# A change to a kernel

A Trainium2 kernel in raw Bass. Each change is traced through the code before it is run; then its result is given, and at the end why.

## The inputs

From the reference program:

~~~python
D_MODEL = 2048
BATCH = 1
SEQ = 512
DEPTH = 1
MIX_W = D_MODEL
POOL_W = MIX_W // 4
POOL_WINDOWS = (2, 4, 8, 16)
POOL_GROUP = POOL_W // len(POOL_WINDOWS)
GLA_W = MIX_W // 4
GLA_HEADS = 4
GLA_DV = GLA_W // GLA_HEADS
GLA_DK = GLA_DV // 2
GLA_RANK = 16
GLA_GATE_NORM = 16.0
GLA_CHUNK = 64
NSA_W = MIX_W // 2
NSA_HEAD_DIM = 64
NSA_HEADS = NSA_W // NSA_HEAD_DIM
NSA_GROUPS = 4
NSA_KV_W = NSA_GROUPS * NSA_HEAD_DIM
CMP_BLOCK = 32
CMP_STRIDE = 16
CMP_HIDDEN = 256
SLC_BLOCK = 64
N_SELECT = 16
WINDOW = 512
NSA_QBLOCK = 32
FORCE_BONUS = 100.0
FFN_HIDDEN = -(-8 * D_MODEL // (3 * 256)) * 256
EPS = 1e-6
IN_SIZES = (
    POOL_W,
    GLA_HEADS * GLA_DK,
    GLA_HEADS * GLA_DK,
    GLA_W,
    GLA_W,
    GLA_RANK,
    NSA_W,
    NSA_KV_W, NSA_KV_W,
    NSA_KV_W, NSA_KV_W,
    NSA_KV_W, NSA_KV_W,
    NSA_HEADS * 3,
)
IN_W = sum(IN_SIZES)
kernel_name = 'hybrid_pool_gla_nsa_block'
_drawn_inputs = setup_inputs
def setup_inputs(seed: int = 0) -> dict:
    key = jax.random.key(seed)
    ks = jax.random.split(key, 20)
    f32 = jnp.float32
    nrm = lambda k, shape, scale: jax.random.normal(k, shape, f32) * scale
    L, D = DEPTH, D_MODEL
    return {
        'x': nrm(ks[0], (BATCH, SEQ, D), 1.0),
        'c': nrm(ks[1], (BATCH, D), 1.0),
        'norm_mix_gain': 1.0 + nrm(ks[2], (L, D), 0.05),
        'norm_ffn_gain': 1.0 + nrm(ks[3], (L, D), 0.05),
        'w_mod': nrm(ks[4], (L, D, 6 * D), 0.5 * D ** -0.5),
        'b_mod': nrm(ks[5], (L, 6 * D), 0.02),
        'w_in': nrm(ks[6], (L, D, IN_W), D ** -0.5),
        'w_out': nrm(ks[7], (L, MIX_W, D), MIX_W ** -0.5),
        'pool_w': nrm(ks[8], (L, len(POOL_WINDOWS), POOL_GROUP, POOL_GROUP), POOL_GROUP ** -0.5),
        'pool_scale': 1.0 + nrm(ks[9], (L, POOL_W), 0.1),
        'gla_w_gk_up': nrm(ks[10], (L, GLA_RANK, GLA_HEADS * GLA_DK), GLA_RANK ** -0.5),
        'gla_b_gk': nrm(ks[11], (L, GLA_HEADS * GLA_DK), 0.02),
        'gla_norm_gain': 1.0 + nrm(ks[12], (L, GLA_DV), 0.05),
        'nsa_q_gain': 1.0 + nrm(ks[13], (L, NSA_HEAD_DIM), 0.05),
        'nsa_k_gain': 1.0 + nrm(ks[14], (L, 3, NSA_HEAD_DIM), 0.05),
        'nsa_cmp_pos': nrm(ks[15], (L, 2, CMP_BLOCK, NSA_HEAD_DIM), 0.02),
        'nsa_cmp_w1': nrm(ks[16], (L, 2, CMP_BLOCK * NSA_HEAD_DIM, CMP_HIDDEN), (CMP_BLOCK * NSA_HEAD_DIM) ** -0.5),
        'nsa_cmp_w2': nrm(ks[17], (L, 2, CMP_HIDDEN, NSA_HEAD_DIM), CMP_HIDDEN ** -0.5),
        'w_ffn_in': nrm(ks[18], (L, D, 2 * FFN_HIDDEN), D ** -0.5),
        'w_ffn_out': nrm(ks[19], (L, FFN_HIDDEN, D), FFN_HIDDEN ** -0.5),
    }
def setup_inputs(seed=0):
    import zlib
    import numpy as np
    out = dict(_drawn_inputs(seed))
    spreads = {}
    factors = {'norm_mix_gain': 4.135,
     'norm_ffn_gain': 3.877,
     'pool_scale': 4.072,
     'gla_w_gk_up': 3.573,
     'gla_b_gk': 38.889,
     'gla_norm_gain': 8.0,
     'nsa_q_gain': 8.0,
     'nsa_k_gain': 8.0,
     'nsa_cmp_pos': 34.26}
    for name, (base, spread) in spreads.items():
        noise = np.random.default_rng([zlib.crc32(name.encode()), seed]).standard_normal(out[name].shape)
        drawn = base * np.exp(spread * noise) if base else spread * noise
        out[name] = jnp.asarray(drawn.astype(out[name].dtype))
    for name, factor in factors.items():
        out[name] = (out[name] * factor).astype(out[name].dtype)
    return out
~~~

## The kernel

This version passes the check below. Parts that the changes do not touch are left out, as marked.

~~~python
from contextlib import ExitStack
import numpy as np
import concourse.bass as bass
from concourse import mybir
P = 128
D = 2048
S = 512
T = S // P
KD = D // P
U = 512
FFN = -(-8 * D // (3 * 256)) * 256
FG = FFN // (4 * P)
H, G, DH = 16, 4, 64
R = H // G
NCMP = 32
CST = 16
LH = 4
LEVELS = (64, 32, 16, 8, 4, 2, 1)
# ... lines 19 to 32 stand in the diff
ACT = mybir.ActivationFunctionType
AX = mybir.AxisListType
class Chain:
    def __init__(self, eng, sem):
        self.eng, self.sem, self.n, self.off = eng, sem, 0, 0
    def __call__(self, ins):
        self.n += 1
        ins.then_inc(self.sem, 1)
        self.eng.wait_ge(self.sem, self.off + self.n)
    def enter(self, i, per):
        self.start, self.per, self.off = self.n, per, i * per
    def leave(self, count):
        assert self.n - self.start == self.per, (self.n - self.start, self.per)
        self.n, self.off = self.start + count * self.per, 0
def layer_kernel(nc, xt, wstream, mstream, vecs, rows, tabs, cmp_tab, up, pool_w, w1, w2, out):
    with ExitStack() as ctx:
        def sem(name):
            return ctx.enter_context(nc.semaphore(name))
        place = [16512]
        def at(name, shape, dt=F32, offset=None):
            size = int(np.prod(shape[1:])) * 4
            if offset is None:
                offset = place[0]
                place[0] += -(-size // 32) * 32
            assert offset + size <= 229344, name
            return nc.alloc_sbuf_tensor_at(name, shape, dt, offset=offset)
        raw = at("raw", [P, RAW, U])
        whi = at("whi", [P, SPLIT, U], F32R)
        wlo = at("wlo", [P, SPLIT, U], F32R)
        ident = at("ident", [P, P])
        ones = at("ones", [P, P])
        vec = at("vec", [P, V_END])
        cact = at("cact", [P, KD])
        modc = at("modc", [P, 96])
        acol = at("acol", [P, KD])
        ss = at("ss", [P, 16])
        rstd = at("rstd", [P, 16])
        pbase = place[0]
        KB = 1024
        xs_base = pbase + 56 * KB
# ... lines 73 to 82 left out
        xs = at("xs", [P, 2, G, 544], F32, xs_base)
# ... lines 84 to 97 left out
        hmH = at("hmH", [P, KD, S], F32R, abase)
        hmL = at("hmL", [P, KD, S], F32R, abase + KD * S * 4)
        xT = at("xT", [P, KD, S], F32, pbase)
        xsq = at("xsq", [P, 2, S], F32, pbase + KD * S * 4)
# ... lines 102 to 108 stand in the diff
        qd[1], kd[1] = at("qd1", [P, 2, S]), at("kd1", [P, 2, S])
        gsq = at("gsq", [P, T, S], F32, pbase + 32 * KB)
        poolD = at("poolD", [P, 4, S], F32, pbase + 24 * KB)
        place[0] = pbase + 40 * KB
# ... lines 113 to 153 left out
        huL = at("huL", [P, 4, S], F32R, pbase + 4 * (KD * S + 4 * S))
        x1sq = at("x1sq", [P, 2, S], F32, tab_base)
        fvar = at("fvar", [P, S], F32, tab_base + 4 * 2 * S)
        gsil = at("gsil", [P, 2, S], F32, tab_base + 4 * 3 * S)
        hfull = at("hfull", [P, 2, S], F32, tab_base + 4 * 5 * S)
# ... lines 159 to 164 stand in the diff
        x_landed, small_landed = [sem(f"x_landed{i}") for i in range(4)], sem("small_landed")
        act_own, dve_own = sem("act_own"), sem("dve_own")
        sq_ready, sq_summed, var_ready, std_ready = sem("sq_ready"), sem("sq_summed"), sem("var_ready"), sem("std_ready")
        xn_ready = sem("xn_ready")
        cact_ready = sem("cact_ready")
        mod_used, mod_summed, hm_ready = sem("mod_used"), sem("mod_summed"), sem("hm_ready")
        mod_pe, mod_read, hm_full, hm_hi = (sem(n) for n in ("mod_pe", "mod_read", "hm_full", "hm_hi"))
        gla_const, nsa_const, dist_landed = sem("gla_const"), sem("nsa_const"), sem("dist_landed")
# ... lines 173 to 177 left out
        o_squared, o_copied, g_silu = sem("o_squared"), sem("o_copied"), sem("g_silu")
        pool_pe, pool_act = sem("pool_pe"), sem("pool_act")
        xs_shift, bd_zeroed, c_saved, c_gt, c_hid, c_hsaved, c_out, c_dve, c_act = (
            sem(n) for n in ("xs_shift", "bd_zeroed", "c_saved", "c_gt", "c_hid", "c_hsaved", "c_out", "c_dve", "c_act"))
        qk_var, qk_std, qk_norm = (sem(n) for n in ("qk_var", "qk_std", "qk_norm"))
        n_qk, n_tr, n_trs = sem("n_qk"), sem("n_tr"), sem("n_trs")
        s_psum, s_saved, p_ready, pt_psum, pt_saved, pv_done = (sem(n) for n in (
            "s_psum", "s_saved", "p_ready", "pt_psum", "pt_saved", "pv_done"))
        cs_psum, cs_ready, cp_ready, cpt_psum, cpt_saved, cpv_done, o_saved = (sem(n) for n in (
            "cs_psum", "cs_ready", "cp_ready", "cpt_psum", "cpt_saved", "cpv_done", "o_saved"))
        m_psum, m_hi, m_lo, mixed = sem("m_psum"), sem("m_hi"), sem("m_lo"), sem("mixed")
        x1_landed, x1_ready, x1_sq, x1_summed, u_ready, f_var, f_std, f_v, f_hi, f_ready = (sem(n) for n in (
            "x1_landed", "x1_ready", "x1_sq", "x1_summed", "u_ready", "f_var", "f_std", "f_v", "f_hi", "f_ready"))
        gate_done, gate_saved, up_saved, h_hi, h_lo, y_done, y_added = (sem(n) for n in (
# ... lines 192 to 198 stand in the diff
                if wait:
                    sp.wait_ge(unit_ready, 2 * j - 6)
                sp.dma_start(raw[:, 2 * slot:2 * slot + 2, :].rearrange("p a b -> p (a b)"),
                             wstream[bass.ds(j * P, P), :]).then_inc(raw_landed[slot], 16)
            def load_mod(m, slot, wait=True, shared=False):
                if wait:
                    sp.wait_ge(mod_used, m - 3)
                    if shared:
                        sp.wait_ge(mod_pe, m - 3)
                sp.dma_start(modw[:, slot, :], mstream[bass.ds(m * P, P), :]).then_inc(mod_landed[slot], 16)
            sp.dma_start(vec[:, :], vecs).then_inc(small_landed, 16)
            sp.dma_start(ident[:, :], tabs[:, 0:P]).then_inc(small_landed, 16)
            sp.dma_start(ones[:, :], tabs[:, P:2 * P]).then_inc(small_landed, 16)
# ... lines 212 to 227 stand in the diff
            with sp.Fori(0, 4) as i:
                for s in range(4):
                    load_units(4 * i + 58 + s, (s + 2) % 4)
                    load_mod(8 * i + 64 + 2 * s, 2 * s % 4)
# ... lines 232 to 258 left out
        def _(pool):
            def low_parts(first, stop):
                with pool.Fori(first, stop) as i:
                    for r in range(8):
                        s = r % SPLIT
                        pool.wait_ge(unit_hi, 8 * i + r + 1)
                        nc.gpsimd.tensor_tensor(wlo[:, s, :], raw[:, r, :], whi[:, s, :].bitcast(F32),
                                                ALU.subtract).then_inc(unit_ready, 1)
            TT = nc.gpsimd.tensor_tensor
            def low_part(u):
# ... lines 269 to 275 stand in the diff
                q_gain = row[:, R_QG:R_QG + DH].unsqueeze(1).to_broadcast([P, T * R, DH])
                TT(qn[:, :, :].rearrange("p t (r d) -> p (t r) d", d=DH),
                   q_tok[:, bass.ds(g, 1), :, :].rearrange("p g t (r d) -> p (g t r) d", d=DH), q_gain, ALU.mult)
# ... lines 279 to 296 left out
        def used(u):
            return u + SPLIT
        @block.tensor
        def _(pe):
            def passes(acc, xa, xb, wa, wb, x_stationary, first, last):
                for n, (xo, wo) in enumerate(((xa, wa), (xb, wa), (xa, wb))):
                    lhs, rhs = (xo, wo) if x_stationary else (wo, xo)
                    ins = nc.tensor.matmul(acc, lhs, rhs, start=first and n == 0, stop=last and n == 2)
                return ins
            def token_block(u0, xH, xL, nk, bank, free, after, shifted):
                for k in range(nk):
                    s = k % SPLIT
                    pe.wait_ge(unit_ready, u0 + (k + 1))
                    for t in range(T):
# ... lines 311 to 317 stand in the diff
                        if t == T - 1:
                            ins.then_inc(unit_used, 1)
# ... lines 320 to 356 stand in the diff
                nc.tensor.matmul(ps[:, 0, :], ones[:, :], xsq[:, k % 2, :], start=k == 0,
                                 stop=k == KD - 1).then_inc(sq_summed, 1)
            def square_pair(d):
                sum_squares(2 * d)
                sum_squares(2 * d + 1)
# ... lines 362 to 369 stand in the diff
                for j in range(4):
# ... lines 371 to 390 stand in the diff
                ins.then_inc(pe_gla, 1)
# ... lines 392 to 475 left out
            def beside(n):
                if n == 0:
                    gate_inputs()
                elif n < 5:
                    level_part(0, n - 1)
                elif 10 <= n < 38:
                    level_part(1 + (n - 10) // 4, (n - 10) % 4)
                elif n == 39:
                    decayed_keys()
                elif 40 <= n < 44:
                    linear_attention(n - 40)
                elif 48 <= n < 52:
                    pool_windows(n - 48)
                elif 52 <= n < 56:
                    pool_mix(n - 52)
                elif 66 <= n < 74:
                    compress(0, 2 * (n - 66))
                elif n == 75:
                    pe.wait_ge(c_hsaved, 1)
                    pe.wait_ge(w2_landed, 16)
                    for m in range(2):
                        ins = nc.tensor.matmul(ps[:, 6, 0:DH], hid[:, m, :], w2s[:, 0, m, :], start=m == 0, stop=m == 1)
                    ins.then_inc(c_out, 1)
                elif n == 78:
                    pe.wait_ge(c_dve, 1)
                    nc.tensor.transpose(ps[:, 7, 0:P], kcn[:, :, :].rearrange("p a b -> p (a b)"),
                                        ident[:, :]).then_inc(c_out, 1)
                elif 79 <= n < 87:
                    compress(1, 2 * (n - 79))
                elif 88 <= n < 92:
                    g = n - 88
                    pe.wait_ge(c_act, g + 1)
                    pe.wait_ge(c_dve, 2)
                    for m in range(2):
                        ins = nc.tensor.matmul(ps[:, 6 + g % 2, 0:DH], hrep[:, m, :], w2s[:, 1, m, :],
                                               start=m == 0, stop=m == 1)
                    ins.then_inc(c_out, 1)
                elif n in (100, 106, 112, 118):
                    if n == 100:
# ... lines 515 to 526 stand in the diff
            NU = len(units)
            with pe.Fori(0, G) as g:
# ... lines 529 to 673 left out
        def _(act):
            A = nc.scalar.activation
            def split(rounds, first, stop):
                for k in range(first, stop):
                    if k % 2 == 0:
                        act.wait_ge(raw_landed[k % 8 // 2], 16 * rounds + 16 * (k // 8 + 1))
                    act.wait_ge(unit_used, 8 * rounds + (k + 1))
                    A(whi[:, k % SPLIT, :], raw[:, k % 8, :], ACT.Copy).then_inc(unit_hi, 1)
            act.wait_ge(small_landed, 48)
            A(cact[:, :], vec[:, V_C:V_C + KD], ACT.Silu).then_inc(cact_ready, 1)
            for k in range(KD):
# ... lines 685 to 687 left out
                    act.wait_ge(sq_summed, k - 1)
# ... lines 689 to 733 stand in the diff
                    ins = A(q_tok[:, 2 * (i - 6):2 * (i - 5), t, :], ps[:, t, :].rearrange("p (g d) -> p g d", g=2),
                            ACT.Copy)
                ins.then_inc(proj_saved, 1)
# ... lines 737 to 745 left out
            def beside(n):
# ... lines 747 to 776 left out
                elif n == 46:
                    act.wait_ge(var_ready, 2)
                    A(rstd[:, :], ss[:, :], ACT.Sqrt).then_inc(std_ready, 1)
                elif 48 <= n < 52:
# ... lines 781 to 786 stand in the diff
                    act.wait_ge(pool_pe, 5 + g)
                    A(poolT[:, g, :], ps[:, 4 + g, :], ACT.Copy,
                      scale=vec[:, V_PSC + g:V_PSC + g + 1]).then_inc(pool_act, 1)
# ... lines 790 to 815 left out
                elif n == 102:
                    act.wait_ge(qk_var, 1)
                    A(rk[:, :, :], rk[:, :, :], ACT.Sqrt).then_inc(qk_std, 1)
                elif n == 120:
# ... lines 820 to 834 stand in the diff
            act.wait_ge(qk_var, 3)
            A(rq[:, 1, :], rq[:, 1, :], ACT.Sqrt).then_inc(qk_std, 1)
            units = [(t, r, b) for t in range(T) for r in range(R) for b in range(2)]
            with act.Fori(0, G) as g:
                act.wait_ge(kz_zeroed, 1)
                for a in range(2):
                    half = slice(a * 64, (a + 1) * 64)
# ... lines 842 to 845 left out
                for b in range(2):
                    act.wait_ge(n_tr, 4 * g + b + 3)
                    for a in range(2):
                        half = slice(a * 64, (a + 1) * 64)
# ... lines 850 to 879 left out
            for k in range(KD):
                if k < 4:
                    src = poolT[:, k, :]
                else:
                    act.wait_ge(m_psum, k - 3)
                    src = ps[:, 4 + k % 4, :]
# ... lines 886 to 950 left out
        def _(dve):
            own = Chain(dve, dve_own)
            V = nc.vector
            V.memset(rstd[:, :], 0.0).then_inc(unit_used, SPLIT)
            V.memset(macc[:, :], 0.0).then_inc(mod_read, 1)
            dve.wait_ge(mod_read, 1)
# ... lines 957 to 963 stand in the diff
                ins = V.scalar_tensor_tensor(out=macc[:, :], in0=src, scalar=scal, in1=macc[:, :],
                                             op0=ALU.mult, op1=ALU.add)
                if e == 0:
                    own(ins)
                else:
                    ins.then_inc(mod_used, 1)
                    dve.wait_ge(mod_used, 8 * q + (d + 1))
            def add_mod(q):
# ... lines 972 to 1025 stand in the diff
                                vec[:, bass.ds(V_B + 32 + 4 * (q - 8), 4)], ALU.add).then_inc(mod_read, 1)
                dve.wait_ge(mod_read, q + 2)
# ... lines 1028 to 1076 left out
            def copies(l):
                for t in range(T):
                    dve.wait_ge(lev_att, 4 * l + t + 1)
                    mask = gmask[:, l:l + 1, :].bitcast(U32).to_broadcast([P, LH, P])
                    src = ps[:, 4 + t, :].rearrange("p (h i) -> p h i", h=LH)
# ... lines 1082 to 1126 left out
            dve.wait_ge(std_ready, 2)
            own(V.reciprocal(rstd[:, :], rstd[:, :]))
            dve.wait_ge(o_copied, T)
            for t in range(T):
                o = v_tok[:, t, :].rearrange("p (h d) -> p h d", h=LH)
                own(V.tensor_tensor(o, o, rstd[:, 4 * t:4 * t + 4].unsqueeze(2).to_broadcast([P, LH, P]), ALU.mult))
                own(V.tensor_tensor(o, o, row[:, R_GLA:R_GLA + P].unsqueeze(1).to_broadcast([P, LH, P]), ALU.mult))
                dve.wait_ge(g_silu, t + 1)
# ... lines 1135 to 1144 stand in the diff
            dve.wait_ge(dve_gla, 6)
            for v in range(2):
                if v:
                    dve.wait_ge(c_hid, 1)
                for i in range(16):
                    src = xs[:, v, :, 2 * i:2 * i + 512].rearrange("p g (n s) -> p g n s", s=CST)[:, :, :, 0]
                    V.tensor_scalar(gt[:, i, :].rearrange("p (g n) -> p g n", g=G), src,
                                    vec[:, V_POS + 16 * v + i:V_POS + 16 * v + i + 1], None, ALU.add).then_inc(c_gt, 1)
# ... lines 1153 to 1340 left out
def shape_tables():
# ... lines 1342 to 1344 left out
    for w in POOL_WINDOWS:
        inside = (s_ <= t_) & (s_ > t_ - w)
        own = (s_ == t_).astype(np.float32)
# ... lines 1348 to 1359 left out
    cmp_tab = bias.reshape(T, P, H * NCMP).transpose(1, 0, 2).reshape(P, T * H * NCMP)
    return tabs, slopes, np.ascontiguousarray(cmp_tab)
def lay_out(a):
    w_in, w_out, w_f, w_y = a["w_in"][0], a["w_out"][0], a["w_ffn_in"][0], a["w_ffn_out"][0]
# ... lines 1364 to 1377 stand in the diff
    gate = [column_tile(w_f, c) for c in range(4 * FG)]
    up = [column_tile(w_f, 4 * FG + c) for c in range(4 * FG)]
    def down(g):
        return np.concatenate([column_tile(w_y[4 * P * g:4 * P * (g + 1)], d) for d in range(KD)])
# ... lines 1382 to 1388 left out
    parts.append(down(FG - 1))
# ... lines 1390 to 1404 stand in the diff
        "xt": a["x"][0].T.reshape(KD, P, S).transpose(1, 0, 2).reshape(P, KD * S), "wstream": stream, "mstream": mstream, "vecs": vecs, "rows": rows,
        "tabs": tabs, "cmp_tab": cmp_tab,
        "up": a["gla_w_gk_up"][0], "pool_w": a["pool_w"][0].transpose(1, 0, 2).reshape(P, 4 * P),
        "w1": a["nsa_cmp_w1"][0].reshape(2, KD, P, 2 * P).transpose(0, 2, 1, 3).reshape(2, P, KD * 2 * P),
# ... lines 1409 to 1421 left out
~~~

## The check

Each version is built for the chip and then run in the instruction-level simulator with its race detector on. The run must end, and the outputs must be finite and agree with the reference within bounds. A version can fail by a data race, a semaphore race, a deadlock, NaN or inf, wrong values, a read of memory that it has not written, or a refusal by the build. The simulator fills memory that was never written with NaN and refuses most reads of bytes that still belong to an earlier tile.

## Change 1, to the kernel above

~~~diff
--- before.py
+++ after.py
@@ -19,14 +19,14 @@
 POOL_WINDOWS = (2, 4, 8, 16)
 EPS = 1e-6
 FAR = 1e30
-UNITS_IN = 16 + 4 + 8 * KD
+UNITS_IN = 28 + 7 * KD + 8
 UNITS_OUT = 4 * KD
 UNITS_FFN = 2 * KD + 16
 UNITS = UNITS_IN + UNITS_OUT + FG * UNITS_FFN
 RAW = 8
 SPLIT = 4
 V_C, V_GMIX, V_GFFN, V_B, V_GKB, V_PSC, V_SLOPE, V_POS, V_END = 0, 16, 32, 48, 144, 146, 150, 166, 198
-M_SHA, M_SCA, M_GA, M_SCF, M_SHF, M_GF = 0, 16, 32, 48, 64, 80
+M_GA, M_SCF, M_SHF, M_GF = 32, 48, 64, 80
 R_QG, R_KG, R_GLA, R_END = 0, 64, 256, 384
 F32, F32R, U32 = mybir.dt.float32, mybir.dt.float32r, mybir.dt.uint32
 ALU = mybir.AluOpType
@@ -102,7 +102,10 @@
         xvar = at("xvar", [P, S], F32, pbase + (KD + 2) * S * 4)
         xrstd = at("xrstd", [P, S], F32, pbase + (KD + 3) * S * 4)
         modw = at("modw", [P, 4, 2 * U], F32, qk_base)
+        modx = at("modx", [P, 4, 2 * U], F32, xs_base)
         macc = at("macc", [P, U], F32, lg_base)
+        pacc = [at(f"pacc{i}", [P, U], F32, pbase + (40 + 2 * i) * KB) for i in range(2)]
+        pacc2 = [at(f"pacc2{i}", [P, U // 2], F32, pbase + (44 + i) * KB) for i in range(2)]
         place[0] = pbase + 24 * KB
         qd, kd = [None, None], [None, None]
         qd[0], kd[0] = at("qd0", [P, 2, S]), at("kd0", [P, 2, S])
@@ -159,6 +162,8 @@
         ps = ctx.enter_context(nc.psum_tensor("ps", [P, 8, U], F32))
         raw_landed = [sem(f"raw_landed{i}") for i in range(4)]
         mod_landed = [sem(f"mod_landed{i}") for i in range(4)]
+        pre_landed = [sem(f"pre_landed{i}") for i in range(8)]
+        mod_scaled, mod_pool, kc_saved = (sem(n) for n in ("mod_scaled", "mod_pool", "kc_saved"))
         unit_hi, unit_ready, unit_used = sem("unit_hi"), sem("unit_ready"), sem("unit_used")
         dve_steps = sem("dve_steps")
         tile_done, proj_saved = sem("tile_done"), sem("proj_saved")
@@ -192,7 +197,16 @@
             "gate_done", "gate_saved", "up_saved", "h_hi", "h_lo", "y_done", "y_added"))
         stored, kz_zeroed = sem("stored"), sem("kz_zeroed")
         block = ctx.enter_context(nc.Block())
-        U_LG, U_N, U_OUT, U_FFN = 16, 20, UNITS_IN, UNITS_IN + UNITS_OUT
+        U_N, U_OUT, U_FFN = 28, UNITS_IN, UNITS_IN + UNITS_OUT
+        def block_units(i):
+            return 8 if i == 3 else KD
+        def block_start(i):
+            return U_N + KD * i - (8 if i > 3 else 0)
+        def tiles_before(i):
+            return 4 + 3 * i - (2 if i > 3 else 0)
+        UNIT_STEPS = (4, 6, 7, 9, 10, 12, 13)
+        def pre_tile(m):
+            return modw[:, m % 8, :] if m % 8 < 4 else modx[:, m % 8 - 4, :]
         @block.sync
         def _(sp):
             def load_units(j, slot, wait=True):
@@ -212,16 +226,25 @@
             for n in range(4):
                 sp.dma_start(xT[:, 4 * n:4 * n + 4, :].rearrange("p a b -> p (a b)"),
                              xt[:, 4 * n * S:(4 * n + 4) * S]).then_inc(x_landed[n], 16)
-            for m in range(4):
-                load_mod(m, m, wait=False)
+            def load_pre(m):
+                if m >= 8:
+                    sp.wait_ge(mod_used, m - 7)
+                    sp.wait_ge(mod_pe, m - 7)
+                    sp.wait_ge(mod_pool, m - 7)
+                sp.dma_start(pre_tile(m), mstream[m * P:(m + 1) * P, :]).then_inc(pre_landed[m % 8], 16)
+            for m in range(8):
+                load_pre(m)
             for j in range(4):
                 load_units(j, j, wait=False)
-            with sp.Fori(1, 16) as i:
+            for m in range(8, 64):
+                load_pre(m)
+                if m in (20, 24, 34, 38, 41, 44, 47, 50, 53, 57, 61):
+                    j = 4 + (20, 24, 34, 38, 41, 44, 47, 50, 53, 57, 61).index(m)
+                    load_units(j, j % 4)
+            load_units(15, 3)
+            with sp.Fori(0, 10) as i:
                 for s in range(4):
-                    load_mod(4 * i + s, s, shared=True)
-            with sp.Fori(0, 13) as i:
-                for s in range(4):
-                    load_units(4 * i + 4 + s, s)
+                    load_units(4 * i + 16 + s, s)
             load_units(56, 0)
             load_units(57, 1)
             sp.wait_ge(c_hid, 2)
@@ -269,7 +292,27 @@
                 pool.wait_ge(unit_hi, u + 1)
                 TT(wlo[:, u % SPLIT, :], raw[:, u % 8, :], whi[:, u % SPLIT, :].bitcast(F32),
                    ALU.subtract).then_inc(unit_ready, 1)
-            low_parts(0, U_OUT // 8)
+            def add_scaled(m):
+                q, d = m // 8, m % 8
+                if d == 0 and q >= 2:
+                    pool.wait_ge(mod_summed, q - 1)
+                pool.wait_ge(mod_scaled, m + 1)
+                src = pre_tile(m)[:, U // 2:U]
+                if d == 0:
+                    ins = nc.gpsimd.tensor_copy(pacc2[q % 2][:, :], src)
+                else:
+                    pool.wait_ge(mod_pool, m)
+                    ins = TT(pacc2[q % 2][:, :], pacc2[q % 2][:, :], src, ALU.add)
+                ins.then_inc(mod_pool, 1)
+            for u in range(4):
+                low_part(u)
+            for m in range(64):
+                add_scaled(m)
+                if m >= 16 and (m % 16) in UNIT_STEPS:
+                    low_part(4 + 7 * (m // 16 - 1) + UNIT_STEPS.index(m % 16))
+            for u in range(25, 32):
+                low_part(u)
+            low_parts(4, U_OUT // 8)
             for u in range(U_OUT // 8 * 8, U_OUT):
                 low_part(u)
             def gains(g):
@@ -311,7 +354,7 @@
                         if k == 0:
                             pe.wait_ge(*free(t))
                             if shifted:
-                                pe.wait_ge(xs_shift, t + 1)
+                                pe.wait_ge(xs_shift, 3 + min(t, 1))
                         tok = slice(t * P, (t + 1) * P)
                         ins = passes(ps[:, bank + t, :], xH[:, k, tok], xL[:, k, tok], whi[:, s, :], wlo[:, s, :],
                                      True, k == 0, k == nk - 1)
@@ -320,37 +363,45 @@
                         elif k == nk - 1:
                             ins.then_inc(tile_done, 1)
                     after(k)
-            def column_block(u0, xH, xL, free, x_ready, bank, after=None):
-                for k in range(KD):
-                    s = k % SPLIT
-                    pe.wait_ge(unit_ready, u0 + (k + 1))
-                    pe.wait_ge(*x_ready(k))
-                    for c in range(4):
-                        if k == 0:
-                            pe.wait_ge(*free(c))
-                        col = slice(c * P, (c + 1) * P)
-                        ins = passes(ps[:, bank + c, :], xH[:, k, :], xL[:, k, :], whi[:, s, col], wlo[:, s, col],
-                                     False, k == 0, k == KD - 1)
-                        if c == 3:
-                            ins.then_inc(unit_used, 1)
-                        elif k == KD - 1:
-                            ins.then_inc(tile_done, 1)
-                    if after is not None:
-                        after(k)
+            def value_block(u0, after):
+                for j in range(8):
+                    s = j % SPLIT
+                    pe.wait_ge(unit_ready, u0 + (j + 1))
+                    for kk in range(2):
+                        k = 2 * j + kk
+                        for c in range(2):
+                            if k == 0:
+                                pe.wait_ge(proj_saved, 12 + c + 1)
+                            col = slice((2 * kk + c) * P, (2 * kk + c + 1) * P)
+                            ins = passes(ps[:, c, :], hmH[:, k, :], hmL[:, k, :], whi[:, s, col], wlo[:, s, col],
+                                         False, k == 0, k == KD - 1)
+                            if k == KD - 1 and c == 0:
+                                ins.then_inc(tile_done, 1)
+                    ins.then_inc(unit_used, 1)
+                    after(2 * j)
+                    after(2 * j + 1)
             def modulate(q, beside=None):
-                pe.wait_ge(mod_read, q + 1)
+                acc = ps[:, 7, 4 * (q % 2):4 * (q % 2) + 4]
+                if q:
+                    pe.wait_ge(mod_read, q + 1)
                 for d in range(8):
-                    pe.wait_ge(mod_landed[d % 4], 32 * q + 16 * (d // 4 + 1))
+                    m = 8 * q + d
+                    pe.wait_ge(pre_landed[m % 8], 16 * (m // 8 + 1))
                     for j in range(2):
-                        ins = nc.tensor.matmul(ps[:, 4 + j, 0:1], modw[:, d % 4, j * P:(j + 1) * P],
-                                               cact[:, 2 * d:2 * d + 1], start=d == 0, stop=False)
+                        ins = nc.tensor.matmul(acc[:, j:j + 1], pre_tile(m)[:, j * P:(j + 1) * P],
+                                               cact[:, 2 * d:2 * d + 1], start=d == 0 and j == 0, stop=False,
+                                               skip_group_check=True)
                     ins.then_inc(mod_pe, 1)
                     if beside is not None:
                         beside(d)
                 pe.wait_ge(mod_used, 8 * q + 8)
                 for j in range(4):
-                    ins = nc.tensor.matmul(ps[:, 4 + j, 0:1], macc[:, j * P:(j + 1) * P], ones[:, 0:1],
-                                           start=j >= 2, stop=True)
+                    nc.tensor.matmul(acc[:, j:j + 1], pacc[q % 2][:, j * P:(j + 1) * P], ones[:, 0:1], start=False,
+                                     stop=j < 2, skip_group_check=True)
+                pe.wait_ge(mod_pool, 8 * q + 8)
+                for j in range(2):
+                    ins = nc.tensor.matmul(acc[:, 2 + j:3 + j], pacc2[q % 2][:, j * P:(j + 1) * P], ones[:, 0:1],
+                                           start=False, stop=True, skip_group_check=True)
                 ins.then_inc(mod_summed, 1)
             def sum_squares(k):
                 pe.wait_ge(sq_ready, k + 1)
@@ -362,8 +413,44 @@
             pe.wait_ge(small_landed, 48)
             pe.wait_ge(cact_ready, 1)
             modulate(0, square_pair)
-            with pe.Fori(1, 8) as i:
-                modulate(i)
+            def first_unit(u):
+                kq, i, s = u // 7, u % 7, u % SPLIT
+                pe.wait_ge(unit_ready, u + 1)
+                if u == 0:
+                    pe.wait_ge(var_ready, 1)
+                if i < 4:
+                    k = 4 * kq + i
+                    pe.wait_ge(hm_ready, k + 1)
+                    for c in range(4):
+                        col = slice(c * P, (c + 1) * P)
+                        ins = passes(ps[:, c, :], hmH[:, k, :], hmL[:, k, :], whi[:, s, col], wlo[:, s, col],
+                                     False, k == 0, k == KD - 1)
+                        if k == KD - 1 and c < 3:
+                            ins.then_inc(tile_done, 1)
+                elif i == 4:
+                    for k in range(4 * kq, 4 * kq + 4):
+                        col = slice((k % 4) * 64, (k % 4) * 64 + 64)
+                        ins = passes(ps[0:64, 4, :], hmH[:, k, :], hmL[:, k, :], whi[:, s, col], wlo[:, s, col],
+                                     False, k == 0, k == KD - 1)
+                else:
+                    for kk in range(2):
+                        k = 4 * kq + 2 * (i - 5) + kk
+                        for c in range(2):
+                            col = slice((2 * kk + c) * P, (2 * kk + c + 1) * P)
+                            ins = passes(ps[:, 5 + c, :], hmH[:, k, :], hmL[:, k, :], whi[:, s, col], wlo[:, s, col],
+                                         False, k == 0, k == KD - 1)
+                            if k == KD - 1 and c == 0:
+                                ins.then_inc(tile_done, 1)
+                ins.then_inc(unit_used, 1)
+            modulate(1)
+            for kq in range(1, 4):
+                for half in range(2):
+                    def at_step(d):
+                        if 8 * half + d in UNIT_STEPS:
+                            first_unit(7 * (kq - 1) + UNIT_STEPS.index(8 * half + d))
+                    modulate(2 * kq + half, at_step)
+            for u in range(21, 28):
+                first_unit(u)
             def sum_columns(q, bank):
                 pe.wait_ge(mod_used, 8 * q + 8)
                 pe.wait_ge(mod_read, q + 1)
@@ -371,20 +458,13 @@
                     ins = nc.tensor.matmul(ps[:, bank, j:j + 1], macc[:, j * P:(j + 1) * P], ones[:, 0:1],
                                            start=True, stop=True)
                 ins.then_inc(mod_summed, 1)
-            pe.wait_ge(mod_read, 9)
-            column_block(0, hmH, hmL, lambda c: (var_ready, 1), lambda k: (hm_ready, k + 1), 0)
-            for k in range(KD):
-                if k % 4 == 0:
-                    pe.wait_ge(unit_ready, U_LG + k // 4 + 1)
-                col = slice((k % 4) * 64, (k % 4) * 64 + 64)
-                ins = passes(ps[0:64, 4, :], hmH[:, k, :], hmL[:, k, :], whi[:, k // 4, col], wlo[:, k // 4, col],
-                             False, k == 0, k == KD - 1)
-                if k % 4 == 3:
-                    ins.then_inc(unit_used, 1)
             def gate_inputs():
                 pe.wait_ge(gla_const, 16 * 5)
                 pe.wait_ge(act_gla, 1)
                 pe.wait_ge(proj_saved, 4)
+                pe.wait_ge(kc_saved, 2)
+                pe.wait_ge(xs_shift, 2)
+                pe.wait_ge(mod_read, 9)
                 for f in range(2):
                     ins = nc.tensor.matmul(ps[:, 4 + f, :], upw[0:16, f * P:(f + 1) * P], lgT[0:16, :], start=True,
                                            stop=True)
@@ -515,12 +595,10 @@
                         pe.wait_ge(c_saved, 1)
                     sum_columns(8 + (n - 100) // 6, 7)
             for i in range(8):
-                u0 = U_N + KD * i
                 if i == 3:
-                    column_block(u0, hmH, hmL, lambda c: (proj_saved, 4 * i + c + 1), lambda k: (hm_ready, KD), 0,
-                                 after=lambda k: beside(KD * i + k))
+                    value_block(block_start(3), lambda k: beside(KD * 3 + k))
                 else:
-                    token_block(u0, hmH, hmL, KD, 0, lambda t: (proj_saved, 4 * i + t + 1),
+                    token_block(block_start(i), hmH, hmL, KD, 0, lambda t: (proj_saved, 20 if i == 4 and t else 4 * i + t + 1),
                                 after=lambda k: beside(KD * i + k), shifted=i == 4)
             pe.wait_ge(c_saved, 1)
             units = [(t, r, b) for t in range(T) for r in range(R) for b in range(2)]
@@ -689,45 +767,65 @@
                 A(xsq[:, k % 2, :], xT[:, k, :], ACT.Square).then_inc(sq_ready, 1)
             act.wait_ge(var_ready, 1)
             A(xrstd[:, :], xvar[:, :], ACT.Sqrt).then_inc(std_ready, 1)
+            def scale_rows(m):
+                act.wait_ge(pre_landed[m % 8], 16 * (m // 8 + 1))
+                part = pre_tile(m)[:, U // 2:U]
+                A(part, part, ACT.Copy, scale=cact[:, 2 * (m % 8):2 * (m % 8) + 1]).then_inc(mod_scaled, 1)
+            def hm_high(k):
+                act.wait_ge(hm_full, k + 1)
+                A(hmH[:, k, :], xT[:, k, :], ACT.Copy).then_inc(hm_hi, 1)
+            act.wait_ge(cact_ready, 1)
+            split(0, 0, 4)
+            for m in range(64):
+                scale_rows(m)
+                if m >= 16 and 2 <= m % 16 < 6:
+                    hm_high(4 * (m // 16 - 1) + m % 16 - 2)
+                if m >= 16 and (m % 16) in UNIT_STEPS:
+                    u = 4 + 7 * (m // 16 - 1) + UNIT_STEPS.index(m % 16)
+                    split(0, u, u + 1)
+            for k in range(12, 16):
+                hm_high(k)
             for dst, src in ((ptab[:, :, :].rearrange("p a b -> p (a b)"), tabs[:, 2 * P:14 * P]),
                              (gmask[:, :, :].rearrange("p a b -> p (a b)"), tabs[:, 14 * P:22 * P]),
                              (row[:, :], rows.partition_broadcast(P)),
                              (poolw[:, :], pool_w), (upw[0:16, :], up)):
                 act.dma_start(dst, src).then_inc(gla_const, 16)
-            split(0, 0, 4)
-            for k in range(KD):
-                act.wait_ge(hm_full, k + 1)
-                A(hmH[:, k, :], xT[:, k, :], ACT.Copy).then_inc(hm_hi, 1)
-                if k >= 4:
-                    split(0, k, k + 1)
-            act.wait_ge(hm_ready, KD)
-            split(0, 16, 19)
+            split(0, 25, 29)
             for c in range(4):
                 if c < 3:
                     act.wait_ge(tile_done, c + 1)
                 else:
-                    act.wait_ge(unit_used, used(16))
+                    act.wait_ge(unit_used, used(25))
                 A(qkT[:, c, :], ps[:, c, :], ACT.Copy, scale=DH ** -0.5 if c < 2 else 1.0).then_inc(proj_saved, 1)
-                if c == 2:
-                    split(0, 19, 20)
-            split(0, 20, 24)
-            act.wait_ge(unit_used, used(20))
+            split(0, 29, 30)
+            act.wait_ge(unit_used, used(26))
             A(lgT[0:64, :], ps[0:64, 4, :], ACT.Copy).then_inc(act_gla, 1)
+            split(0, 30, 31)
+            for c in range(2):
+                if c == 0:
+                    act.wait_ge(tile_done, 4)
+                else:
+                    act.wait_ge(unit_used, used(28))
+                for a in range(2):
+                    ins = A(xs[0:64, 0, 2 * c + a, 0:S], ps[a * 64:(a + 1) * 64, 5 + c, :], ACT.Copy)
+                ins.then_inc(kc_saved, 1)
+            split(0, 31, 32)
             def high(u):
                 if u % 2 == 0:
                     act.wait_ge(raw_landed[u % 8 // 2], 16 * (u // 8 + 1))
                 act.wait_ge(unit_used, u + 1)
                 A(whi[:, u % SPLIT, :], raw[:, u % 8, :], ACT.Copy).then_inc(unit_hi, 1)
             def save_tile(i, t):
-                if t < 3:
-                    act.wait_ge(tile_done, 3 * i + 3 + t + 1)
+                if t < (1 if i == 3 else 3):
+                    act.wait_ge(tile_done, tiles_before(i) + t + 1)
                 else:
-                    act.wait_ge(unit_used, used(U_N + KD * (i + 1)))
+                    act.wait_ge(unit_used, used(block_start(i + 1)))
                 if i == 3:
                     for a in range(2):
-                        g = 2 * (t % 2) + a
-                        ins = A(xs[0:64, t // 2, g, 0:S], ps[a * 64:(a + 1) * 64, t, :], ACT.Copy)
-                elif i < 6:
+                        ins = A(xs[0:64, 1, 2 * t + a, 0:S], ps[a * 64:(a + 1) * 64, t, :], ACT.Copy)
+                    ins.then_inc(proj_saved, 2)
+                    return
+                if i < 6:
                     dst = (u_tok, v_tok, g_tok, None, kv_tok[0], kv_tok[1])[i]
                     ins = A(dst[:, t, :], ps[:, t, :], ACT.Copy)
                 else:
@@ -781,6 +879,7 @@
                     g = n - 48
                     act.wait_ge(pool_pe, g + 1)
                     A(poolD[:, g, :], ps[:, 4 + g, :], ACT.Copy).then_inc(pool_act, 1)
+                    act.wait_ge(proj_saved, 13 + g)
                     A(g_tok[:, g, :], g_tok[:, g, :], ACT.Silu).then_inc(g_silu, 1)
                 elif 52 <= n < 56:
                     g = n - 52
@@ -820,15 +919,20 @@
                     act.wait_ge(qk_var, 2)
                     A(rq[:, 0, :], rq[:, 0, :], ACT.Sqrt).then_inc(qk_std, 1)
             for i in range(8):
-                for k in range(KD):
-                    u = U_N + KD * i + k
-                    if k == KD - 1:
-                        for t in range(3):
+                last = block_units(i) - 1
+                for k in range(last + 1):
+                    u = block_start(i) + k
+                    if k == last:
+                        for t in range(1 if i == 3 else 3):
                             save_tile(i, t)
                     high(u + 4)
-                    if k == KD - 1:
-                        save_tile(i, 3)
-                    beside(KD * i + k)
+                    if k == last:
+                        save_tile(i, 1 if i == 3 else 3)
+                    if i == 3:
+                        beside(KD * i + 2 * k)
+                        beside(KD * i + 2 * k + 1)
+                    else:
+                        beside(KD * i + k)
             o = 2 * P
             act.dma_start(dist[:, :], tabs[:, o + 20 * P:o + 24 * P]).then_inc(dist_landed, 16)
             act.dma_start(cmpb[:, :, :].rearrange("p a b -> p (a b)"), cmp_tab).then_inc(nsa_const, 16)
@@ -957,7 +1061,7 @@
             def mod_step(q, d, e):
                 src, scal = modw[:, d % 4, e * U:(e + 1) * U], cact[:, 2 * d + e:2 * d + e + 1]
                 if e == 0:
-                    dve.wait_ge(mod_landed[d % 4], 32 * q + 16 * (d // 4 + 1))
+                    dve.wait_ge(mod_landed[d % 4], 32 * (q - 8) + 16 * (d // 4 + 1))
                 if d == 0 and e == 0:
                     own(V.tensor_scalar(macc[:, :], src, scal, None, ALU.mult))
                     return
@@ -972,54 +1076,65 @@
                 for d in range(8):
                     mod_step(q, d, 0)
                     mod_step(q, d, 1)
-            def half_mod(i):
+            def pre_mod(q, inside=None):
+                acc = pacc[q % 2]
+                if q >= 2:
+                    dve.wait_ge(mod_summed, q - 1)
                 for d in range(8):
-                    dve.wait_ge(mod_landed[d % 4], 32 * i + 16 * (d // 4 + 1))
-                    src, scal = modw[:, d % 4, U:2 * U], cact[:, 2 * d + 1:2 * d + 2]
+                    m = 8 * q + d
+                    dve.wait_ge(pre_landed[m % 8], 16 * (m // 8 + 1))
+                    src, scal = pre_tile(m)[:, U:2 * U], cact[:, 2 * d + 1:2 * d + 2]
                     if d == 0:
-                        own(V.tensor_scalar(macc[:, :], src, scal, None, ALU.mult))
+                        ins = V.tensor_scalar(acc[:, :], src, scal, None, ALU.mult)
                     else:
-                        own(V.scalar_tensor_tensor(out=macc[:, :], in0=src, scalar=scal, in1=macc[:, :],
-                                                   op0=ALU.mult, op1=ALU.add))
-                    V.scalar_tensor_tensor(out=macc[:, U // 2:U], in0=modw[:, d % 4, U // 2:U],
-                                           scalar=cact[:, 2 * d:2 * d + 1], in1=macc[:, U // 2:U],
-                                           op0=ALU.mult, op1=ALU.add).then_inc(mod_used, 1)
-                    dve.wait_ge(mod_used, 8 * i + (d + 1))
-                dve.wait_ge(mod_summed, i + 1)
-                V.tensor_tensor(modc[:, bass.ds(4 * i, 4)], ps[:, 4:8, 0], vec[:, bass.ds(V_B + 4 * i, 4)],
-                                ALU.add).then_inc(mod_read, 1)
+                        ins = V.scalar_tensor_tensor(out=acc[:, :], in0=src, scalar=scal, in1=acc[:, :],
+                                                     op0=ALU.mult, op1=ALU.add)
+                    ins.then_inc(mod_used, 1)
+                    dve.wait_ge(mod_used, m + 1)
+                    if d == 1 and inside is not None:
+                        inside()
+            def pre_columns(q):
+                dve.wait_ge(mod_summed, q + 1)
+                V.tensor_tensor(modc[:, 4 * q:4 * q + 4], ps[:, 7, 4 * (q % 2):4 * (q % 2) + 4],
+                                vec[:, V_B + 4 * q:V_B + 4 * q + 4], ALU.add).then_inc(mod_read, 1)
+                dve.wait_ge(mod_read, q + 2)
+            def modulate_rows(kq):
+                own(V.scalar_tensor_tensor(out=acol[:, 4 * kq:4 * kq + 4], in0=modc[:, 8 * kq + 4:8 * kq + 8], scalar=1.0,
+                                           in1=vec[:, V_GMIX + 4 * kq:V_GMIX + 4 * kq + 4], op0=ALU.add, op1=ALU.mult))
+                dve.wait_ge(xn_ready, 4 * kq + 4)
+                for k in range(4 * kq, 4 * kq + 6):
+                    if k < 4 * kq + 4:
+                        V.tensor_scalar(xT[:, k, :], xT[:, k, :], acol[:, k:k + 1], modc[:, 8 * kq + k % 4:8 * kq + k % 4 + 1],
+                                        ALU.mult, ALU.add).then_inc(hm_full, 1)
+                    if k >= 4 * kq + 2:
+                        dve.wait_ge(hm_hi, k - 1)
+                        V.tensor_tensor(hmL[:, k - 2, :], xT[:, k - 2, :], hmH[:, k - 2, :].bitcast(F32),
+                                        ALU.subtract).then_inc(hm_ready, 1)
+            def normalise_rows(kq):
+                dve.wait_ge(std_ready, 1)
+                for k in range(4 * kq, 4 * kq + 4):
+                    V.tensor_tensor(xT[:, k, :], xT[:, k, :], xrstd[:, :], ALU.mult).then_inc(xn_ready, 1)
             dve.wait_ge(cact_ready, 1)
-            with dve.Fori(0, 2) as i:
-                own.enter(i, 8)
-                half_mod(i)
-            own.leave(2)
+            pre_mod(0)
             dve.wait_ge(sq_summed, KD)
             own(V.tensor_scalar(xvar[:, :], ps[:, 0, :], 1.0 / D, EPS, ALU.mult, ALU.add))
             V.reciprocal(xvar[:, :], xvar[:, :]).then_inc(var_ready, 1)
-            with dve.Fori(0, 4) as i:
-                own.enter(i, 8)
-                half_mod(i + 2)
-                dve.wait_ge(std_ready, 1)
-                for k in range(4):
-                    x_k = xT[:, bass.ds(4 * i + k, 1), :].rearrange("p a b -> p (a b)")
-                    V.tensor_tensor(x_k, x_k, xrstd[:, :], ALU.mult).then_inc(xn_ready, 1)
-            own.leave(4)
-            with dve.Fori(0, 2) as i:
-                own.enter(i, 8)
-                half_mod(i + 6)
-            own.leave(2)
-            dve.wait_ge(mod_read, 9)
-            own(V.scalar_tensor_tensor(out=acol[:, :], in0=modc[:, 16:32], scalar=1.0, in1=vec[:, V_GMIX:V_GMIX + 16],
-                                       op0=ALU.add, op1=ALU.mult))
-            dve.wait_ge(xn_ready, KD)
-            for k in range(KD + 1):
-                if k < KD:
-                    V.tensor_scalar(xT[:, k, :], xT[:, k, :], acol[:, k:k + 1], modc[:, k:k + 1],
-                                    ALU.mult, ALU.add).then_inc(hm_full, 1)
-                if k:
-                    dve.wait_ge(hm_hi, k)
-                    V.tensor_tensor(hmL[:, k - 1, :], xT[:, k - 1, :], hmH[:, k - 1, :].bitcast(F32),
-                                    ALU.subtract).then_inc(hm_ready, 1)
+            pre_mod(1, lambda: pre_columns(0))
+            normalise_rows(0)
+            for kq in range(1, 4):
+                def last_rows():
+                    pre_columns(2 * kq - 1)
+                    modulate_rows(kq - 1)
+                pre_mod(2 * kq, last_rows)
+                normalise_rows(kq)
+                pre_mod(2 * kq + 1, lambda: pre_columns(2 * kq))
+            pre_columns(7)
+            modulate_rows(3)
+            for c in range(2):
+                dve.wait_ge(kc_saved, c + 1)
+                for a in range(2):
+                    ins = V.tensor_copy(xs[64:128, 0, 2 * c + a, 0:S - 1], ps[a * 64:(a + 1) * 64, 5 + c, 1:S])
+                ins.then_inc(xs_shift, 1)
             def finish_mod(q, bank):
                 dve.wait_ge(mod_summed, q + 1)
                 V.tensor_tensor(modc[:, bass.ds(32 + 4 * (q - 8), 4)], ps[:, bank, 0:4],
@@ -1135,10 +1250,10 @@
                 V.tensor_tensor(v_tok[:, t, :], v_tok[:, t, :], g_tok[:, t, :], ALU.mult).then_inc(dve_gla, 1)
             dve.wait_ge(pool_act, 8)
             V.memset(bd[:, :, :], 0.0).then_inc(bd_zeroed, 1)
-            for c in range(4):
-                dve.wait_ge(proj_saved, 17 + c)
+            for c in range(2):
+                dve.wait_ge(proj_saved, 18 + 2 * c)
                 for a in range(2):
-                    ins = V.tensor_copy(xs[64:128, c // 2, 2 * (c % 2) + a, 0:S - 1], ps[a * 64:(a + 1) * 64, c, 1:S])
+                    ins = V.tensor_copy(xs[64:128, 1, 2 * c + a, 0:S - 1], ps[a * 64:(a + 1) * 64, c, 1:S])
                 ins.then_inc(xs_shift, 1)
             dve.wait_ge(xs_shift, 4)
             dve.wait_ge(proj_saved, 20)
@@ -1364,14 +1479,20 @@
     units = np.zeros((UNITS, P, U), np.float32)
     def k_tiles(w):
         return w.reshape(-1, P, w.shape[1])
-    units[0:16] = k_tiles(w_in[:, 512:1024])
+    qk, kc, vc = (k_tiles(w_in[:, c:c + n]) for c, n in ((512, U), (3088, 256), (3344, 256)))
     narrow = k_tiles(np.concatenate([w_in[:, 2048:2064], w_in[:, 4624:4672]], axis=1))
-    for k in range(KD):
-        units[16 + k // 4, :, (k % 4) * 64:(k % 4) * 64 + 64] = narrow[k]
-    n = 20
-    for c in (0, 1024, 1536, 3088, 3600, 4112, 2064, 2576):
-        units[n:n + KD] = k_tiles(w_in[:, c:c + U])
-        n += KD
+    def pairs(tiles):
+        return tiles.reshape(-1, 2, P, U // 2).transpose(0, 2, 1, 3).reshape(-1, P, U)
+    for kq in range(4):
+        units[7 * kq:7 * kq + 4] = qk[4 * kq:4 * kq + 4]
+        for k in range(4):
+            units[7 * kq + 4, :, k * 64:(k + 1) * 64] = narrow[4 * kq + k]
+        units[7 * kq + 5:7 * kq + 7] = pairs(kc[4 * kq:4 * kq + 4])
+    n = 28
+    for c in (0, 1024, 1536, None, 3600, 4112, 2064, 2576):
+        part = pairs(vc) if c is None else k_tiles(w_in[:, c:c + U])
+        units[n:n + len(part)] = part
+        n += len(part)
     def column_tile(w, c):
         tile = w[:, c * P:(c + 1) * P]
         return tile.reshape(-1, 4, P, P).transpose(0, 2, 1, 3).reshape(-1, P, U)
@@ -1390,15 +1511,18 @@
     units[n:] = np.concatenate(parts)
     stream = units.reshape(UNITS // 2, 2, P, U).transpose(0, 2, 1, 3).reshape(UNITS // 2 * P, 2 * U)
     order = (0, 1, 2, 4, 3, 5)
-    w_mod = a["w_mod"][0].reshape(8, 2, P, 6, 4, U)[:, :, :, order]
-    mstream = w_mod.transpose(3, 4, 0, 2, 1, 5).reshape(24 * 8 * P, 2 * U)
-    b_mod = a["b_mod"][0].reshape(6, D)
+    def quarters(m):
+        m = m[list(order)].reshape(24, *m.shape[2:])
+        return np.concatenate([m[[0, 4, 1, 5, 2, 6, 3, 7]], m[8:]])
+    w_mod = a["w_mod"][0].reshape(8, 2, P, 6, 4, U).transpose(3, 4, 0, 2, 1, 5)
+    mstream = quarters(w_mod).reshape(24 * 8 * P, 2 * U)
+    b_mod = quarters(a["b_mod"][0].reshape(6, 4, U)).reshape(24 * U)
     def cols(v):
         return v.reshape(-1, P).T
     tabs, slopes, cmp_tab = shape_tables()
     pos = a["nsa_cmp_pos"][0].reshape(2, 16, P).transpose(2, 0, 1).reshape(P, 32)
     vecs = np.concatenate([cols(a["c"][0]), cols(a["norm_mix_gain"][0]), cols(a["norm_ffn_gain"][0]),
-                           *[cols(b_mod[i]) for i in order], cols(a["gla_b_gk"][0]),
+                           cols(b_mod), cols(a["gla_b_gk"][0]),
                            cols(a["pool_scale"][0]), np.broadcast_to(slopes, (P, H)), pos], axis=1)
     rows = np.concatenate([a["nsa_q_gain"][0], a["nsa_k_gain"][0].reshape(-1), a["gla_norm_gain"][0]])
     return {
~~~

### Trace

1. Hunks in order.
- Constants: `UNITS_IN = 28 + 7 * KD + 8`; `M_SHA` and `M_SCA` go.
- Buffers: `modx` at `xs_base`; `pacc` and `pacc2` at pbase+40..46 KB.
- Semaphores: `pre_landed[8]`, `mod_scaled`, `mod_pool`, `kc_saved`.
- SP: 64 `load_pre` in 8 slots, with unit loads between them.
- Pool: `add_scaled`, with low parts before, between and after.
- PE: `modulate` in bank 7, `first_unit` in banks 0-6, `value_block` in banks 0-1, new waits in `gate_inputs`.
- ACT: `scale_rows`, `hm_high`, early kc save into `xs`, constant DMAs moved later, new save counts.
- DVE: `pre_mod`, `pre_columns`, row pieces, kc shift, two-step vc shift.
- Host: units and `w_mod`/`b_mod` reordered.

2. Unit count. 28+112+8 = 148, and the old 16+4+128 = 148, so `U_OUT` and everything later keep their numbers. `block_start(3)`=76, `block_start(4)`=84, and block 7 runs 132..147. Pool handles 0-3, then 4..24 inside the 64 trips, 25..31, `low_parts(4, 18)` for 32..143, and 144..147. Each unit appears once, in order.

3. Host layout. Order [0,4,1,5,2,6,3,7] puts shift quarter kq at `modc` 8kq and scale at 8kq+4. `modulate_rows` reads `modc[:, 8*kq+4:8*kq+8]` and `8*kq + k % 4`; `b_mod` gets the same permutation. `pairs` gives column (2kk+c)*128, as both matmul loops slice it. The old 512-column part at 3088 becomes kc at 3088 and vc at 3344. These values agree.

4. Is each product summed once? The e=0 row: columns 0..255 go to PE directly, 256..511 through ACT scale and Pool to `pacc2`. The e=1 row goes to `pacc` on DVE. PE adds `pacc` to four columns and `pacc2` to columns 2 and 3. Only d=0, j=0 has `start`; the Trainium skill's PSUM page says that clears bits over the whole bank, and an unstarted matmul onto a clear bit overwrites. Column 1 and columns 2-3 therefore begin fresh. Could the clear hurt the preceding q? `pe.wait_ge(mod_read, q + 1)` needs `pre_columns(q-1)` done, which also prevents a bank 7 collision with DVE.

5. Slot reuse. `load_pre(8)` waits for `mod_used`, `mod_pe` and `mod_pool` at 1; `load_pre(63)` waits at 56, so tile 55 is consumed. Pool's count implies ACT finished its in-place scale, through `mod_scaled`. Two DMAs of one slot never fly together on one `pre_landed`. `pacc[q%2]` and `pacc2[q%2]` are overwritten after `mod_summed, q - 1`, set by the modulate of q-2.

6. Does startup lock? ACT reaches `split` after `var_ready` 1; that needs the 16 squares, which PE sums inside its d loop before waiting on `mod_pool` 8. DVE needs only tiles 0..7, loaded without wait. Pool's first low parts need `unit_hi` 4, covered by the initial `unit_used` 4. The chain moves.

7. Middle trip, kq=1. DVE stops after m=17 in `last_rows`; `pre_columns(1)` needs `mod_summed` 2, which is independent. `hm_hi` 1..4 come from ACT at m=18..21. ACT at m=20 splits unit 4, needing `unit_used` 5, i.e. PE `first_unit(0)` at d=4; that needs `hm_ready` 1, given after `hm_hi` 1. SP can load through m=25 with `mod_used` at 18 and enough PE and Pool progress. Nothing in this ring closes.

8. SP unit waits, `2*j - 6`. j=6 at m=34 needs unit 5, lowered at m=22. j=7 at 38: unit 7, m=25. j=9 at 44: unit 11, m=36. j=10 at 47: unit 13, m=39. j=13 at 57: unit 19, m=54. j=14 at 61: unit 21, m=57. j=15 after the loop: unit 23, m=60. Every needed unit is at or before the tile already loaded. Conversely, unit 12 (pair 6) is split at m=38 and loaded at 34; unit 16 at 44, loaded at 41. No cycle.

9. Counts out of the first phase. `tile_done` reaches 3 from qk and 4 from kc. Then `tiles_before` 4, 7, 10, 13, 14: block 3 adds one. qk's fourth tile waits `used(25)` (u=24), lg `used(26)`, kc's second `used(28)`; all match. ACT's `split` of 28..31 needs units 24..27 done, consistent with the program order around the saves.

10. Bank ordering. `first_unit(0)` waits `var_ready` before reusing bank 0. Banks 4, 5, 6 and 7 are released to `gate_inputs` by `act_gla`, `kc_saved`, `xs_shift` 2 and `mod_read` 9. DVE reads bank 5+c only after `kc_saved` c+1, so no concurrent ACT read.

11. Block 3. `value_block` waits for `proj_saved` 13 and 14, the block 2 saves of those banks. Two saves add 2 each: 18, 20. DVE shifts after 18 and 20. Block 4 tile 0 waits 17 (hence 18) and `xs_shift` 3; other tiles wait 20 and 4. Banks 2 and 3 were saved by 16. ACT calls `beside` twice per unit, as PE does. The added `proj_saved, 13 + g` covers the same-engine read of `g_tok`.

12. Removed waits. ACT's `hm_ready, KD` went; does a `qkT` write meet live `xT`? Its `tile_done` comes after PE waited `hm_ready` 16, so DVE's last `xT` reads are over. In `modulate_rows` each subtraction follows `hm_hi`, which followed `hm_full`.

13. Space. `xrstd` ends at pbase+40 KB; `pacc` starts there, `pacc2` ends at 46 KB. Allocations made from pbase+40 KB are left out. The constant DMAs now follow `hm_high(15)`, hence `hm_full` 16, hence `mod_summed` 8, so they cannot overwrite live accumulators even if they share bytes. `modx` takes 16384 bytes of `xs`'s 17408; ACT's kc write follows `tile_done` 4, which PE gives after `mod_used` and `mod_pool` 64.

14. Does `xs[0:64, 0]` now live across GLA over another buffer? The allocations and the value of `qk_base` are left out, so this stays unsettled. Later `load_mod(64..)` waits `c_hid` 2, long after the tiles. The `mod_landed` count restarts with `32 * (q - 8)`, matching no early use of that semaphore.

15. Legality. Pool touches SBUF only; ACT Copy with a [P,1] scale appears in `poolT`; matmul outputs stay in one bank.

16. Forecast. No printed line shows a fault. The riskiest new access is kc's early write over `modx` in `xs`, closed by `act.wait_ge(tile_done, 4)` behind PE's `mod_pool, 8 * q + 8`; the left-out address map is the remaining doubt. A pass is expected.

Verdict before the run: it passes the check (chance of passing: 77 in 100).

### Result

The version passed the check. It also gave the right result on a Trainium2 chip.

## Why change 1 passed

A near version failed with a data race:

~~~text
RaceCondition: Single-core race (core 0)
READ(g_tok_63) without proper synchronization with prior op WRITE(g_tok_63) which is Activation instruction #223, but this READ is only synchronized with Activation instructions through #222.
Prior Instruction I-7770 : ACT Activation wait:S[tile_done]>=13 out=[dt.float32@g_tok_63_set+1024:[[2048, 128], [1, 512]]] in=[dt.float32@ps_set+1024:[[4096, 128], [1, 512]], 0, 1, 0] func=ActivationFunctionType.Copy  update:S[proj_saved]++1
Current Instruction I-7788 : ACT Activation out=[dt.float32@g_tok_63_set+1024:[[2048, 128], [1, 512]]] in=[dt.float32@g_tok_63_set+1024:[[2048, 128], [1, 512]], 0, 1, 0] func=ActivationFunctionType.Silu  update:S[g_silu]++1
~~~

From that version to this one:

~~~diff
--- before.py
+++ after.py
@@ -164,5 +164,5 @@
         mod_landed = [sem(f"mod_landed{i}") for i in range(4)]
         pre_landed = [sem(f"pre_landed{i}") for i in range(8)]
-        mod_scaled, mod_pool, mod_sums, kc_saved = (sem(n) for n in ("mod_scaled", "mod_pool", "mod_sums", "kc_saved"))
+        mod_scaled, mod_pool, kc_saved = (sem(n) for n in ("mod_scaled", "mod_pool", "kc_saved"))
         unit_hi, unit_ready, unit_used = sem("unit_hi"), sem("unit_ready"), sem("unit_used")
         dve_steps = sem("dve_steps")
@@ -296,5 +296,5 @@
                 q, d = m // 8, m % 8
                 if d == 0 and q >= 2:
-                    pool.wait_ge(mod_sums, q - 1)
+                    pool.wait_ge(mod_summed, q - 1)
                 pool.wait_ge(mod_scaled, m + 1)
                 src = pre_tile(m)[:, U // 2:U]
@@ -403,5 +403,5 @@
                     ins = nc.tensor.matmul(acc[:, 2 + j:3 + j], pacc2[q % 2][:, j * P:(j + 1) * P], ones[:, 0:1],
                                            start=False, stop=True, skip_group_check=True)
-                ins.then_inc(mod_sums, 1)
+                ins.then_inc(mod_summed, 1)
             def sum_squares(k):
                 pe.wait_ge(sq_ready, k + 1)
@@ -880,4 +880,5 @@
                     act.wait_ge(pool_pe, g + 1)
                     A(poolD[:, g, :], ps[:, 4 + g, :], ACT.Copy).then_inc(pool_act, 1)
+                    act.wait_ge(proj_saved, 13 + g)
                     A(g_tok[:, g, :], g_tok[:, g, :], ACT.Silu).then_inc(g_silu, 1)
                 elif 52 <= n < 56:
@@ -1079,5 +1080,5 @@
                 acc = pacc[q % 2]
                 if q >= 2:
-                    dve.wait_ge(mod_sums, q - 1)
+                    dve.wait_ge(mod_summed, q - 1)
                 for d in range(8):
                     m = 8 * q + d
@@ -1094,5 +1095,5 @@
                         inside()
             def pre_columns(q):
-                dve.wait_ge(mod_sums, q + 1)
+                dve.wait_ge(mod_summed, q + 1)
                 V.tensor_tensor(modc[:, 4 * q:4 * q + 4], ps[:, 7, 4 * (q % 2):4 * (q % 2) + 4],
                                 vec[:, V_B + 4 * q:V_B + 4 * q + 4], ALU.add).then_inc(mod_read, 1)
~~~

The near version broke at the in-place Silu on `g_tok[:, g, :]`. Block 2 saves that tile at `proj_saved` 13 + g, and without the added line no printed ACT wait names that count. In the kernel before change 1, `column_block` waited `proj_saved` 13 to 16 at its first step, before PE ran `pool_windows`; ACT's `pool_pe` wait therefore implied all four saves. `value_block` uses two banks and waits only 13 and 14, so `pool_pe` now covers g = 0 and 1 only. `act.wait_ge(proj_saved, 13 + g)` restores the order for g = 2 and 3.

The message fits. I-7770 waits `S[tile_done]>=13`, which is block 2, t = 2 (10 + 2 + 1), and offset 1024 is 2 × 512. I-7788 is the Silu of that tile, synchronised only through #222, one save short. Tile 3 likely has the same gap (not run). The other lines of the diff merge `mod_sums` into `mod_summed`, on which `finish_mod` counts on from 9; the near version would likely have stalled there later (not run), and the message does not concern them.

The deciding rule shows in the message: the checker asks for a wait or an explicit drain even between two ACT instructions when one reads what the other wrote. The Trainium skill's VectorE page says much the same of DVE, where a same-engine read-after-write with no wait was measured stale. Other ACT instructions lie between the two here, and that page says one intervening DVE op removes the staleness on DVE; whether a chip without this wait would read stale bytes was not run.

The trace in hindsight. The forecast was right. Step 11 decided it in passing: it noted that `proj_saved, 13 + g` covers the same-engine read of `g_tok`, and that block 3 waits only 13 and 14, but did not join the two or see that `pool_pe` had carried the order before. Step 16 ranked the kc write over `modx` as riskiest; the near run points to the Silu instead. Steps 13 and 14 left the address map open because its lines are left out; the pass settles this for the simulator, and the correct chip result agrees.

To carry over. When a matmul block is cut to fewer banks, list the saves its dropped waits had proved to later instructions on the saving engine, and check that each read of those tiles still follows a wait that implies the save, directly or through another engine, or an explicit drain.
